# A change to a kernel

A Trainium2 kernel in Tile. Each change is traced through the code before it is run; then its result is given, and at the end why.

## The inputs

From the reference program:

~~~python
D_MODEL = 1024
BATCH = 1
SEQ = 2048
DEPTH = 2
N_MEM = 256
N_MIXERS = 2
N_A = (DEPTH + 1) // 2
N_B = DEPTH // 2
MIX_WIDTH = D_MODEL
MEM_HEADS = 4
MEM_HEAD_DIM = MIX_WIDTH // 4 // MEM_HEADS
MEM_WIDTH = MEM_HEADS * MEM_HEAD_DIM
MIXER_WIDTH = MIX_WIDTH - MEM_WIDTH
GLA_HEADS = 4
GLA_DV = MIXER_WIDTH // GLA_HEADS
GLA_DK = GLA_DV // 2
GLA_HK = GLA_HEADS * GLA_DK
GLA_GATE_RANK = 16
GLA_GATE_TAU = 16.0
GLA_CHUNK = 64
GLA_IN = 2 * GLA_HK + MIXER_WIDTH + GLA_GATE_RANK + MEM_WIDTH + MIX_WIDTH
DIL_GROUPS = ((128, 1), (512, 4), (2048, 16))
DIL_HEADS = 6
DIL_HEAD_DIM = MIXER_WIDTH // DIL_HEADS
DIL_IN = len(DIL_GROUPS) * 3 * MIXER_WIDTH + MEM_WIDTH + MIX_WIDTH
ROPE_THETA = 500000.0
ROPE_DIM = DIL_HEAD_DIM // 4
NORM_EPS = 1e-6
kernel_name = "hybrid_gla_dilated_memxattn"
_drawn_inputs = setup_inputs
def setup_inputs(seed: int = 0) -> dict:
    key = jax.random.key(seed)
    ks = jax.random.split(key, 16)
    f32 = jnp.float32
    nrm = lambda k, shape, scale: jax.random.normal(k, shape, f32) * scale
    return {
        "x": nrm(ks[0], (BATCH, SEQ, D_MODEL), 1.0),
        "mem": nrm(ks[1], (BATCH, N_MEM, D_MODEL), 1.0),
        "mem_norm_w": 1.0 + nrm(ks[2], (D_MODEL,), 0.02),
        "norm_w": 1.0 + nrm(ks[3], (DEPTH, D_MODEL), 0.02),
        "w_memkv": nrm(ks[4], (DEPTH, D_MODEL, 2 * MEM_WIDTH), D_MODEL ** -0.5),
        "w_out": nrm(ks[5], (DEPTH, MIX_WIDTH, D_MODEL), MIX_WIDTH ** -0.5),
        "w_in_a": nrm(ks[6], (N_A, D_MODEL, GLA_IN), D_MODEL ** -0.5),
        "w_gate_up": nrm(ks[7], (N_A, GLA_GATE_RANK, GLA_HK), GLA_GATE_RANK ** -0.5),
        "b_gate": nrm(ks[8], (N_A, GLA_HK), 0.1),
        "gla_norm_w": 1.0 + nrm(ks[9], (N_A, GLA_DV), 0.02),
        "w_in_b": nrm(ks[10], (N_B, D_MODEL, DIL_IN), D_MODEL ** -0.5),
        "final_norm_w": 1.0 + nrm(ks[11], (D_MODEL,), 0.02),
    }
def setup_inputs(seed=0):
    import zlib
    import numpy as np
    out = dict(_drawn_inputs(seed))
    spreads = {}
    factors = {'mem_norm_w': 8.0,
     'norm_w': 3.057,
     'b_gate': 2.872,
     'gla_norm_w': 5.984,
     'final_norm_w': 2.829}
    for name, (base, spread) in spreads.items():
        noise = np.random.default_rng([zlib.crc32(name.encode()), seed]).standard_normal(out[name].shape)
        drawn = base * np.exp(spread * noise) if base else spread * noise
        out[name] = __import__('jax').numpy.asarray(drawn.astype(out[name].dtype))
    for name, factor in factors.items():
        out[name] = (out[name] * factor).astype(out[name].dtype)
    return out
~~~

## The kernel

This version passes the check below. Parts that the changes do not touch are left out, as marked.

~~~python
import math
from contextlib import ExitStack
import concourse.bass as bass
import concourse.tile as tile
from concourse import mybir
F32 = mybir.dt.float32
F32R = mybir.dt.float32r
F16 = mybir.dt.float16
BF16 = mybir.dt.bfloat16
I32 = mybir.dt.int32
AF = mybir.ActivationFunctionType
ALU = mybir.AluOpType
AX = mybir.AxisListType
P = 128
T = 2048
D = 1024
KT = 8
NB = 16
EPS = 1e-6
HA = 4
DK = 96
# ... lines 22 to 28 left out
MANUAL = ("PE", "DVE", "Activation", "Pool")
SUMS_AT = (6, 8, 10, 12, 13, 14)
SWAP = [(i + 16) % 32 for i in range(32)]
def trunk(ctx, tc, a, out):
    nc = tc.nc
    PE, V, A, G, SY = nc.tensor, nc.vector, nc.scalar, nc.gpsimd, nc.sync
    uid = [0]
    def tl(pool, shape, dt, tag):
        uid[0] += 1
        return pool.tile(shape, dt, name=f"{tag}_{uid[0]}", tag=tag)
# ... lines 39 to 41 left out
    PS = bass.MemoryType.PSUM
    ps_mm = ctx.enter_context(pool("ps_mm", 2, space=PS))
    ps_tr = ctx.enter_context(pool("ps_tr", 2, space=PS))
    ps_g = ctx.enter_context(pool("ps_g", 2, space=PS))
    ps_o = ctx.enter_context(pool("ps_o", 1, space=PS))
    ps_x = ctx.enter_context(pool("ps_x", 1, space=PS))
    dram = ctx.enter_context(pool("dram", 1, space=bass.MemoryType.DRAM))
    cp = ctx.enter_context(pool("const", 1))
    sp = ctx.enter_context(pool("small", 4))
    stg = ctx.enter_context(pool("stg", 1))
    def bank(p_):
        return tl(p_, [P, 512], F32, p_.name)
# ... lines 54 to 58 left out
    ident = cload("ident", [P, P])
    id16 = tl(cp, [P, P], F16, "id16")
    V.tensor_copy(id16, ident)
    ones = tl(cp, [P, P], BF16, "ones")
# ... lines 63 to 65 left out
    def col(n=1):
        ncol[0] += n
        return cols[:, ncol[0] - n:ncol[0]]
    eps = col()
    G.memset(eps, EPS)
    tiny = col()
    G.memset(tiny, 2.0 ** -40)
    lscale = col()
# ... lines 74 to 76 left out
    def bcast_row(ap, n):
        return bass.AP(tensor=ap.tensor, offset=ap.offset, ap=[[0, P], [1, n]])
    def pow2(dst_s, dst_inv, src, lo, target):
        e = tl(sp, [P, 1], F32, "p2e")
        V.tensor_scalar(out=e, in0=src, scalar1=lo, scalar2=None, op0=ALU.max)
        V.tensor_scalar(out=e.bitcast(I32), in0=e.bitcast(I32), scalar1=0x7F800000,
                        scalar2=None, op0=ALU.bitwise_and)
        V.tensor_scalar(out=dst_inv, in0=e, scalar1=1.0 / target, scalar2=None, op0=ALU.mult)
        V.reciprocal(dst_s, dst_inv)
# ... lines 86 to 89 left out
    def norm_scale(raw, junk, cps, dve_sq=False):
        rm = tl(sp, [P, 2], F32, "rm")
# ... lines 92 to 98 left out
        rb = tl(sp, [P, 1], BF16, "rb")
        V.tensor_tensor(out=rb, in0=rm[:, 0:1], in1=rm[:, 1:2], op=ALU.add)
        tot = bank(cps)[:, 0:1]
        PE.matmul(tot, ones, rb, start=True, stop=True)
        s = tl(sp, [P, 1], F32, "ws")
        A.activation(out=s, in_=tot, func=AF.Ln, bias=tiny)
        A.activation(out=s, in_=s, func=AF.Exp, scale=-0.5, bias=lscale)
        V.tensor_scalar(out=s.bitcast(I32), in0=s.bitcast(I32), scalar1=0x7F800000, scalar2=None,
                        op0=ALU.bitwise_and)
        inv = col()
        V.reciprocal(inv, s)
        return s, inv
    def load_w(wt, srcs, n, invh, staging, tag, cps, dve_sq=False):
        raw = tl(staging, [P, KT, n], F32, tag)
        for c0, ap in srcs:
            m = ap.shape[1]
            v = ap.rearrange("(k p) n -> p k n", p=P)
            for k0 in (0, 4):
                SY.dma_start(raw[:, k0:k0 + 4, c0:c0 + m], v[:, k0:k0 + 4, :])
        s, inv = norm_scale(raw, [wt[:, 1, 4 * i:4 * i + 4, :].bitcast(BF16) for i in range(2)], cps, dve_sq)
        for i in range(2):
            ks = slice(4 * i, 4 * i + 4)
            A.activation(out=wt[:, 0, ks], in_=raw[:, ks], func=AF.Copy, scale=s)
            V.scalar_tensor_tensor(out=wt[:, 1, ks], in0=raw[:, ks], scalar=s, in1=wt[:, 0, ks],
                                   op0=ALU.mult, op1=ALU.subtract)
        if invh is not None:
            V.tensor_tensor(out=inv, in0=inv, in1=invh, op=ALU.mult)
        return inv
    def load_w256(ap, invh, wpool, spool=None, cps=None):
        wt = tl(wpool, [P, 2, KT, 256], F16, "w")
# ... lines 129 to 131 left out
        A.activation(out=t, in_=ss, func=AF.Ln, scale=1.0 / dim, bias=eps)
        A.activation(out=t, in_=t, func=AF.Exp, scale=-0.5)
# ... lines 134 to 137 left out
        A.activation(out=j, in_=x, func=AF.Square, accum_out=ss)
        return ss
    def split_T(src, n, emit):
        for k0 in range(0, n, 4):
            k1 = min(k0 + 4, n)
            t = bank(ps_tr)
            for k in range(k0, k1):
                PE.transpose(t[:, (k - k0) * P:(k - k0 + 1) * P], src[:, k * P:(k + 1) * P], ident)
            emit(k0, k1, t[:, :(k1 - k0) * P])
    def split_P(src, n, hl, pt):
        fl = hl.rearrange("p a n -> p (a n)")
        hi, lo = fl[:, :n], fl[:, n:2 * n]
        A.activation(out=hi, in_=src, func=AF.Copy)
# ... lines 151 to 155 left out
        PE.matmul(o, sh, mh, start=first, stop=False)
        PE.matmul(o, sh, ml, start=False, stop=False)
        PE.matmul(o, sl, mh, start=False, stop=last)
# ... lines 159 to 162 left out
    def mem_kv(i, memT, spools):
# ... lines 164 to 169 left out
        for j, w in ((0, wk), (1, wv)):
# ... lines 171 to 176 left out
            rm = tl(sp, [P, 1], BF16, "rb")
            V.tensor_reduce(out=rm, in_=t, axis=AX.X, op=ALU.max, apply_absolute_value=True)
            tot = colsum(rm)
# ... lines 180 to 199 left out
        V.tensor_scalar(out=sc, in0=iq, scalar1=invs[0], scalar2=0.125 / SQ, op0=ALU.mult, op1=ALU.mult)
# ... lines 201 to 206 left out
        A.activation(out=q2[:, :, 0, :], in_=tv, func=AF.Copy, scale=SQ)
        V.scalar_tensor_tensor(out=q2[:, :, 1, :], in0=tv, scalar=SQ, in1=q2[:, :, 0, :], op0=ALU.mult,
                               op1=ALU.subtract)
# ... lines 210 to 240 left out
    def mem_pv(mem, sd, om, po):
# ... lines 242 to 245 left out
        for hh in range(2):
            pth, ptl = ps[hh]
            for jj in range(2):
                j = hh * 2 + jj
                for m in range(2):
                    ts = slice((jj * 2 + m) * P, (jj * 2 + m + 1) * P)
# ... lines 252 to 256 left out
        V.reciprocal(den, den)
        V.tensor_scalar(out=den, in0=den, scalar1=ov, scalar2=None, op0=ALU.mult)
        A.activation(out=om, in_=o[:, 256:512], func=AF.Copy)
        V.tensor_tensor(out=om, in0=o[:, 0:256], in1=om, op=ALU.add)
        omv = om.rearrange("p (h d) -> p h d", h=4)
        V.tensor_tensor(out=omv, in0=omv, in1=den.unsqueeze(2).to_broadcast([P, 4, 64]), op=ALU.mult)
    def silu(ps, n, inv, neg, dst, wk, etag="e"):
        e = tl(wk, [P, 512], F32, etag)
        for c0 in range(0, n, 512 if len(inv) == 1 else 256):
            j = c0 // 256
            w = min(n, 512) if len(inv) == 1 else 256
            V.tensor_scalar(out=e[:, c0:c0 + w], in0=ps[:, c0:c0 + w], scalar1=neg[j], scalar2=87.0,
                            op0=ALU.mult, op1=ALU.min)
        A.activation(out=e[:, :n], in_=e[:, :n], func=AF.Exp)
        A.activation(out=e[:, :n], in_=e[:, :n], func=AF.Ln, bias=one1)
        A.activation(out=e[:, :n], in_=e[:, :n], func=AF.Exp, scale=-1.0)
        for c0 in range(0, n, 512 if len(inv) == 1 else 256):
            j = c0 // 256
            w = min(n, 512) if len(inv) == 1 else 256
            V.scalar_tensor_tensor(out=dst[:, c0:c0 + w], in0=ps[:, c0:c0 + w], scalar=inv[j],
                                   in1=e[:, c0:c0 + w], op0=ALU.mult, op1=ALU.mult)
    def neg_of(inv):
        t = col()
        V.tensor_scalar(out=t, in0=inv, scalar1=-1.0, scalar2=None, op0=ALU.mult)
        return t
    x, w_in_a, w_in_b = a["x"], a["w_in_a"], a["w_in_b"]
    hT_d = [tl(dram, [P, 2, KT, P], F16, f"hTd{b}") for b in range(NB)]
    og_d = [tl(dram, [P, 768], F32, f"ogd{b}") for b in range(NB)]
    x1_d = tl(dram, [T, D], F32, "x1d")
    o_d = [[tl(dram, [P, T], F32, f"od{h}_{g}") for g in range(3)] for h in range(6)]
    st_d = [tl(dram, [2, 3, T], F32, f"std{h}") for h in range(6)]
    f_d = [tl(dram, [4, 3, 512], F32, f"fd{h}") for h in range(6)]
    kv_d = tl(dram, [2, 4, P, 512], F16, "kvd")
    a21_d = tl(dram, [P, 2, 4, T // 2], F16, "a21d")
    s_d = {n: tl(dram, [P, 8, 2, 4, P], F16, n + "d") for n in ("S1", "S2", "S3", "S4")}
    v_d = {(hp, g, i): tl(dram, [P, 4, 2, 4, P], F16, f"vd{hp}_{g}_{i}") for hp in range(3) for g in range(3)
           for i in range(2)}
    sg_d = {h: tl(dram, [P, T], F32, f"sgd{h}") for h in range(8)}
    qm_d = [tl(dram, [P, 4, 512], F16, f"qmd{c}") for c in range(4)]
    br_d = [tl(dram, [P, 4, KT, P], F32, f"brd{c}") for c in range(4)]
    pa_ctx = ctx.enter_context(ExitStack())
    wp = pa_ctx.enter_context(pool("wpa", 5))
    ca = pa_ctx.enter_context(pool("ca", 1))
    sga = pa_ctx.enter_context(pool("sga", 1))
    cn = pa_ctx.enter_context(pool("cn", 1))
    def norm_w_scaled(i, p_, apply=True):
        nwb = tl(p_, [P, D], F32, f"nwb{i}")
        SY.dma_start(nwb, bcast_row(a["norm_w"][i], D))
        m = tl(sp, [P, 1], F32, "rm")
        V.tensor_reduce(out=m, in_=nwb, axis=AX.X, op=ALU.max, apply_absolute_value=True)
        s = tl(sp, [P, 1], F32, "ws")
        inv = col()
        pow2(s, inv, m, 2.0 ** -20, 2.0 ** 9)
        if not apply:
            s0 = col()
            V.tensor_copy(s0, s)
            return nwb, inv, s0
        V.tensor_scalar(out=nwb, in0=nwb, scalar1=s, scalar2=None, op0=ALU.mult)
        return nwb, inv
    with ExitStack() as c1:
        k1 = c1.enter_context(pool("k1", 2, "right"))
        k2 = c1.enter_context(pool("k2", 1, "right"))
        k0 = c1.enter_context(pool("k0", 1, "right"))
        w1 = c1.enter_context(pool("w1", 1, "right"))
        s1 = c1.enter_context(pool("s1", 1, "right"))
        def load_x(b):
# ... lines 323 to 351 stand in the diff
                xts[b + 1] = load_x(b + 1)
            hl = tl(k2, [P, 2, D], F16, "hl")
            ss = tl(sp, [P, 1], F32, "ss")
            A.activation(out=hl[:, 1].bitcast(BF16), in_=xt, func=AF.Square, accum_out=ss)
            yield
            r = rstd_of(ss, 1, D)
            V.scalar_tensor_tensor(out=xt, in0=xt, scalar=r, in1=nw0, op0=ALU.mult, op1=ALU.mult)
            yield
            A.activation(out=hl[:, 0], in_=xt, func=AF.Copy, scale=sh0)
            yield
            V.scalar_tensor_tensor(out=hl[:, 1], in0=xt, scalar=sh0, in1=hl[:, 0], op0=ALU.mult, op1=ALU.subtract)
            hT = tl(k1, [P, 2, KT, P], F16, "hT")
# ... lines 364 to 381 stand in the diff
            SY.dma_start(wraw[r0:r0 + 16, :], a["w_gate_up"])
            if r0 != 32:
                SY.dma_start(wraw[r0 + 16:r0 + 17, :], a["b_gate"])
# ... lines 385 to 395 stand in the diff
            G.memset(t.bitcast(F32), 0.0)
            G.memset(t[:, 16:17].bitcast(F32), 1.0)
            G.memset(t[:, 80:81].bitcast(F32), 1.0)
            gls.append(t)
        tr2 = tl(k0, [P, 2, P], F32, "tr2")
# ... lines 401 to 407 stand in the diff
        cmask = tl(k2, [P, P], I32, "cmask")
        SY.dma_start(cmask, a["cmask"])
        ATs = []
        for i in range(2):
            t = tl(k2, [P, 512], F32, f"AT{i}")
            G.memset(t, 0.0)
# ... lines 414 to 429 stand in the diff
            glT = d["glT"] = tl(k2, [96, P], F32R, "glT")
            V.tensor_copy(glT, t[:96, :P])
        def pre_v(d, j):
            if j == 0:
                d["p1"] = bank(ps_mm)
            o = d["p1"][:, j * 256:(j + 1) * 256]
            proj(o, d["hT"], (wv0, wv1)[j], 0, 256)
# ... lines 437 to 443 stand in the diff
            la = d["la"] = tl(k2, [P, 384], F32, "la")
            A.activation(out=la, in_=z[:, :384], func=AF.Abs)
            A.activation(out=la, in_=la, func=AF.Exp, scale=-1.0)
            A.activation(out=la, in_=la, func=AF.Ln, bias=one1)
            V.scalar_tensor_tensor(out=la, in0=z[:, :384], scalar=0.0, in1=la, op0=ALU.min,
                                   op1=ALU.subtract)
        def pre_la(d):
            d["lah"] = tl(k2, [P, 384], F32R, "lah")
            d["lal"] = tl(k2, [P, 384], F32R, "lal")
            A.activation(out=d["lah"], in_=d["la"], func=AF.Copy)
            V.tensor_tensor(out=d["lal"], in0=d["la"], in1=d["lah"].bitcast(F32), op=ALU.subtract)
        def pre_eb(d):
            bb = bank(ps_g)
            PE.matmul(bb[:, :384], tri, d["lah"], start=True, stop=False)
            PE.matmul(bb[:, :384], tri, d["lal"], start=False, stop=True)
            for nm, sg_ in (("enb", -1.0), ("eb", 1.0)):
                d[nm] = tl(k1, [P, 384], F32, nm)
                A.activation(out=d[nm], in_=bb[:, :384], func=AF.Exp, scale=sg_)
        def pre_elb(d):
            br = bank(ps_g)
            PE.matmul(br[:, :384], rev, d["lah"], start=True, stop=False)
            PE.matmul(br[:, :384], rev, d["lal"], start=False, stop=True)
            for h in range(HA):
                PE.matmul(br[:DK, 384 + 2 * h:386 + 2 * h], d["la"][:, h * DK:(h + 1) * DK], ind, start=True,
                          stop=True)
            d["elb"] = tl(k1, [P, 384], F32, "elb")
            d["dec"] = tl(k1, [DK, 8], F32, "dec")
            A.activation(out=d["elb"], in_=br[:, :384], func=AF.Exp)
            A.activation(out=d["dec"], in_=br[:DK, 384:392], func=AF.Exp)
        def scaled(dst, ps, inv):
            V.scalar_tensor_tensor(out=dst, in0=ps, scalar=inv, in1=dst, op0=ALU.mult, op1=ALU.mult)
        def pre_k(d):
# ... lines 476 to 490 stand in the diff
            scaled(d["eb"][:, 0:256], d["p3"][:, 0:256], iqs[:, 0:1])
        def heads(t):
            return t.rearrange("p (h n) -> p h n", h=HA)
        def gla_T(d):
            d0 = d["dec"].rearrange("p (h c) -> p h c", c=2)[:, :, 0:1].to_broadcast([DK, HA, P])
            t = bank(ps_tr)
            for h in range(HA):
                PE.transpose(t[:DK, h * P:(h + 1) * P], d["enb"][:, h * DK:(h + 1) * DK], ident)
            kT = d["kT"] = tl(k1, [DK, 512], F32, "kT")
            A.activation(out=kT, in_=t[:DK, :], func=AF.Copy)
            t = bank(ps_tr)
            for h in range(HA):
                PE.transpose(t[:DK, h * P:(h + 1) * P], d["eb"][:, h * DK:(h + 1) * DK], ident)
            qT = d["qT"] = tl(k1, [DK, 512], F32, "qT")
            A.activation(out=qT, in_=t[:DK, :], func=AF.Copy)
            qs = d["qs"] = tl(k1, [DK, 512], F32, "qs")
            V.tensor_tensor(out=heads(qs), in0=heads(t[:DK, :]), in1=d0, op=ALU.mult)
        def gla_A(d):
            am = bank(ps_g)
            for h in range(HA):
                hs_ = slice(h * P, (h + 1) * P)
                PE.matmul(am[:, hs_], d["kT"][:, hs_], d["qT"][:, hs_], start=True, stop=True)
            AT = d["AT"] = ATs[d["b"] % 2]
            V.copy_predicated(heads(AT), cmask.unsqueeze(1).to_broadcast([P, HA, P]), heads(am))
        def gla_o(d, S):
            v, elb, dec, AT, qs = (d[k] for k in ("v", "elb", "dec", "AT", "qs"))
            ob = d["ob"] = [bank(ps_o), bank(ps_x)]
            for h in range(HA):
                o = ob[h // 2][:, (h % 2) * DV:(h % 2 + 1) * DV]
                PE.matmul(o, AT[:, h * P:(h + 1) * P], v[:, h * DV:(h + 1) * DV], start=True, stop=False)
                PE.matmul(o, qs[:, h * P:(h + 1) * P], S[:, h, :], start=False, stop=True)
            Sn = tl(k1, [DK, HA, DV], F32, "S")
            for hp in range(2):
                t = bank(ps_g)
                for h in (2 * hp, 2 * hp + 1):
                    PE.matmul(t[:DK, (h % 2) * DV:(h % 2 + 1) * DV], elb[:, h * DK:(h + 1) * DK],
                              v[:, h * DV:(h + 1) * DV], start=True, stop=True)
                for h in (2 * hp, 2 * hp + 1):
                    V.scalar_tensor_tensor(out=Sn[:, h, :], in0=S[:, h, :], scalar=dec[:, 2 * h + 1:2 * h + 2],
                                           in1=t[:DK, (h % 2) * DV:(h % 2 + 1) * DV], op0=ALU.mult, op1=ALU.add)
            d["ss"] = tl(sp, [P, 4], F32, "ss4")
            oj = tl(k2, [P, DV], BF16, "oj")
            for h in range(HA):
                A.activation(out=oj, in_=ob[h // 2][:, (h % 2) * DV:(h % 2 + 1) * DV], func=AF.Square,
                             accum_out=d["ss"][:, h:h + 1])
            return Sn
        def gla_out(d):
            r4 = rstd_of(d["ss"], 4, DV)
            og = tl(k1, [P, 768], F32, "og")
            for h in range(HA):
                V.scalar_tensor_tensor(out=og[:, h * DV:(h + 1) * DV],
                                       in0=d["ob"][h // 2][:, (h % 2) * DV:(h % 2 + 1) * DV],
                                       scalar=r4[:, h:h + 1], in1=gnw, op0=ALU.mult, op1=ALU.mult)
            SY.dma_start(og_d[d["b"]], og)
        def mem_rows():
            mnw = tl(wp, [P, D], F32, "w")
            SY.dma_start(mnw, bcast_row(a["mem_norm_w"], D))
            mts = tl(sga, [P, 2, D], F32, "stg")
            for m in range(2):
                SY.dma_start(mts[:, m, :], a["mem"][m * P:(m + 1) * P, :])
            yield
            rs = []
            for m in range(2):
                ss = tl(sp, [P, 1], F32, "ss")
                A.activation(out=memT[:, 0:2].bitcast(BF16), in_=mts[:, m, :], func=AF.Square, accum_out=ss)
                yield
                rs.append(rstd_of(ss, 1, D))
            for m in range(2):
# ... lines 559 to 561 left out
                for k0_ in (0, 4):
# ... lines 563 to 565 left out
                    V.tensor_copy(memT[:, k0_:k0_ + 4, m * P:(m + 1) * P], t.rearrange("p (k n) -> p k n", n=P))
                    yield
        def mem_load(i):
            ws_ = []
            for j, sp_ in enumerate((stg, sga)):
                w = tl(sp_, [P, KT, 256], F32, "stg")
                SY.dma_start(w, a["w_memkv"][i, :, j * 256:(j + 1) * 256].rearrange("(k p) n -> p k n", p=P))
                ws_.append(w)
            return ws_
        def mem_steps(i, ws_, kv):
            invs = kvi[i]
            for j, w in enumerate(ws_):
                t = bank(ps_mm)
                for m in range(2):
                    for k in range(KT):
                        ms = slice(m * P, (m + 1) * P)
                        PE.matmul(t[:, m * 256:(m + 1) * 256], w[:, k, ms] if j == 0 else memT[:, k, ms],
                                  memT[:, k, :] if j == 0 else w[:, k, :], start=k == 0, stop=k == KT - 1)
                rm = tl(sp, [P, 1], BF16, "rb")
                V.tensor_reduce(out=rm, in_=t, axis=AX.X, op=ALU.max, apply_absolute_value=True)
                yield
                tot = colsum(rm)
                s = tl(sp, [P, 1], F32, "ws")
                inv = col()
                pow2(s, inv, tot, 2.0 ** -40, 2.0 ** 13)
                invs.append(inv)
                A.activation(out=kv[:, 2 * j, :], in_=t, func=AF.Copy, scale=s)
                V.scalar_tensor_tensor(out=kv[:, 2 * j + 1, :], in0=t, scalar=s, in1=kv[:, 2 * j, :],
                                       op0=ALU.mult, op1=ALU.subtract)
                yield
            SY.dma_start(kv_d[i].rearrange("j p n -> p j n"), kv)
        def w2_load(x):
            c0 = 1552 if x == 0 else 1808 + (x - 1) * 256
            raw = tl((stg, sga)[x % 2], [P, KT, 256], F32, "stg")
            v = w_in_a[:, c0:c0 + 256].rearrange("(k p) n -> p k n", p=P)
            for k0_ in (0, 4):
                SY.dma_start(raw[:, k0_:k0_ + 4, :], v[:, k0_:k0_ + 4, :])
            return raw
        def w2_steps(raw):
            wt = tl(wp, [P, 2, KT, 256], F16, "w")
            rm = tl(sp, [P, 2], F32, "rm")
            for i in range(2):
                ks = slice(4 * i, 4 * i + 4)
                A.activation(out=wt[:, 1, ks].bitcast(BF16), in_=raw[:, ks], func=AF.Square,
                             accum_out=rm[:, i:i + 1])
                yield
            rb = tl(sp, [P, 1], BF16, "rb")
            V.tensor_tensor(out=rb, in0=rm[:, 0:1], in1=rm[:, 1:2], op=ALU.add)
            yield
            tot = colsum(rb)
            s = tl(sp, [P, 1], F32, "ws")
            A.activation(out=s, in_=tot, func=AF.Ln, bias=tiny)
            A.activation(out=s, in_=s, func=AF.Exp, scale=-0.5, bias=lscale)
            V.tensor_scalar(out=s.bitcast(I32), in0=s.bitcast(I32), scalar1=0x7F800000, scalar2=None,
                            op0=ALU.bitwise_and)
            inv = col()
            V.reciprocal(inv, s)
            V.tensor_tensor(out=inv, in0=inv, in1=invh0, op=ALU.mult)
            yield
            for i in range(2):
                ks = slice(4 * i, 4 * i + 4)
                A.activation(out=wt[:, 0, ks], in_=raw[:, ks], func=AF.Copy, scale=s)
                yield
                V.scalar_tensor_tensor(out=wt[:, 1, ks], in0=raw[:, ks], scalar=s, in1=wt[:, 0, ks],
                                       op0=ALU.mult, op1=ALU.subtract)
            w2.append((wt, inv))
        blk = [dict(b=b) for b in range(NB)]
# ... lines 633 to 658 stand in the diff
        xts[2] = load_x(2)
        for _ in ga_steps(2):
            pass
        memT = tl(s1, [P, KT, NMEM], F32, "stg")
        kvi = [[], []]
        act = []
        def tick(k=1):
            for _ in range(k):
                if act:
                    if next(act[0], 0) is not None:
                        act.pop(0)
        c1.enter_context(tc.manual_schedule(engines={getattr(mybir.EngineType, e_) for e_ in MANUAL}))
        kvr = w2r = None
        for b in range(NB):
            n = blk_hT(b + 2) if b + 2 < NB else None
            m = blk[b + 1] if b + 1 < NB else None
            if b + 3 < NB:
                act.insert(0, ga_steps(b + 3))
            if b == 0:
                act.append(mem_rows())
            if b in (2, 11):
                kvr = mem_load(b // 11)
            if b == 3:
                kvs = mem_steps(0, kvr, tl(wp, [P, 4, 512], F16, "w"))
            if w2r is not None:
                act.append(w2_steps(w2r))
            w2r = w2_load(b - 5) if 5 <= b < 10 else None
            S = gla_o(blk[b], S)
            if b in (4, 5, NB - 1):
                next(kvs)
            if n:
                pre_gl(n)
            gla_out(blk[b])
            if n:
                pre_v(n, 0)
                pre_glT(n)
                tick(2)
                pre_v(n, 1)
                pre_z(n)
                pre_v_out(n)
            else:
                if b == NB - 2:
                    kvs = mem_steps(1, kvr, tl(k1, [P, 4, 512], F16, "x"))
                next(kvs)
# ... lines 703 to 705 left out
            if n:
                pre_la(n)
# ... lines 708 to 711 left out
            if n:
                pre_qk(n)
                tick(2)
                pre_eb(n)
                pre_k_out(n, "enb")
                pre_q(n)
                tick(2)
                pre_elb(n)
                pre_k_out(n, "elb")
                pre_qk_out(n)
                pre_q_out(n)
            if b in (3, 4):
                next(kvs)
# ... lines 725 to 733 left out
    with ExitStack() as c2:
# ... lines 735 to 741 left out
        V.tensor_scalar(out=bmix, in0=bmix, scalar1=14.0, scalar2=None, op0=ALU.mult)
        bv = tl(sp, [P, 1], F32, "rm")
        V.tensor_scalar(out=bv, in0=kvi[0][1], scalar1=2.0 ** 14, scalar2=None, op0=ALU.mult)
        V.tensor_tensor(out=bmix, in0=bv, in1=bmix, op=ALU.max)
        mhs = ((stg, "stg"), (sga, "stg"))
        def a2_q(b):
            hT = tl(k1, [P, 2, KT, P], F16, "hT")
# ... lines 749 to 770 left out
        def a2_branch(b, om, sg, st):
# ... lines 772 to 784 left out
            def emit(k0, k1_, t):
                hi = bT[:, 0, k0:k1_, :].rearrange("p k n -> p (k n)")
                A.activation(out=hi, in_=t, func=AF.Copy)
                V.tensor_tensor(out=bT[:, 1, k0:k1_, :].rearrange("p k n -> p (k n)"), in0=t, in1=hi,
                                op=ALU.subtract)
            split_T(sg, KT, emit)
            return bT
        def a2_out(b, bT, it):
            cj = tl(sp, [P, 4], F32, "cj")
            V.tensor_scalar(out=cj, in0=iwo, scalar1=it, scalar2=None, op0=ALU.mult)
            xt = tl(k1, [P, D], F32, "x")
# ... lines 796 to 806 left out
        def a2_h2(b, xt):
# ... lines 808 to 817 left out
            def emit(k0, k1_, t):
                tv = t.rearrange("p (k n) -> p k n", n=P)
                hi = h2T[:, 0, k0:k1_, b * P:(b + 1) * P]
                A.activation(out=hi, in_=tv, func=AF.Copy)
                V.tensor_tensor(out=h2T[:, 1, k0:k1_, b * P:(b + 1) * P], in0=tv, in1=hi, op=ALU.subtract)
# ... lines 823 to 854 left out
        hT, om = a2_q(0)
        for j in range(4):
            wt = tl(wo_p, [P, 2, KT, 256], F16, f"wo{j}")
# ... lines 858 to 866 left out
        xt = None
        for b in range(NB):
            bT = a2_branch(b, om, gt[0], gt[1])
            it = gt[2]
            if b + 1 < NB:
                hT, om = a2_q(b + 1)
# ... lines 873 to 878 left out
            xt = xo
# ... lines 880 to 896 left out
    wp = c3.enter_context(pool("wpb", 6))
# ... lines 898 to 908 left out
        for k0 in (0, 4):
            SY.dma_start(d["raw"][:, k0:k0 + 4, j * P:(j + 1) * P], v[:, k0:k0 + 4, :])
    def pair_sq(d):
        d["w"] = [tl(wp, [P, 2, KT, P], F16, "w") for _ in range(d["m"])]
        d["rm"] = tl(sp, [P, 2], F32, "rm")
        for j in range(d["m"]):
            A.activation(out=d["w"][j][:, 1].bitcast(BF16), in_=d["raw"][:, :, j * P:(j + 1) * P], func=AF.Square,
                         accum_out=d["rm"][:, j:j + 1])
    def pair_sum(d, cps, common=False):
        n = d["n"] = 1 if common else d["m"]
        rb = tl(sp, [P, n], BF16, f"rb{n}")
        if common:
            V.tensor_tensor(out=rb, in0=d["rm"][:, 0:1], in1=d["rm"][:, 1:2], op=ALU.add)
        else:
            V.tensor_copy(rb, d["rm"][:, 0:n])
        tot = bank(cps)[:, 0:n]
        PE.matmul(tot, ones, rb, start=True, stop=True)
        d["sc"] = tl(sp, [P, n], F32, f"ws{n}")
        A.activation(out=d["sc"], in_=tot, func=AF.Ln, bias=tiny)
        A.activation(out=d["sc"], in_=d["sc"], func=AF.Exp, scale=-0.5, bias=lscale)
    def pair_scale(d):
        n, m, s = d["n"], d["m"], d["sc"]
        V.tensor_scalar(out=s.bitcast(I32), in0=s.bitcast(I32), scalar1=0x7F800000, scalar2=None,
                        op0=ALU.bitwise_and)
        inv = col(n)
        V.reciprocal(inv, s)
        V.tensor_scalar(out=inv, in0=inv, scalar1=invh1, scalar2=None, op0=ALU.mult)
# ... lines 936 to 942 left out
        A.activation(out=d["w"][j][:, 0], in_=d["raw"][:, :, j * P:(j + 1) * P], func=AF.Copy, scale=d["s"][j])
    def pair_lo(d, j):
        w = d["w"][j]
        V.scalar_tensor_tensor(out=w[:, 1], in0=d["raw"][:, :, j * P:(j + 1) * P], scalar=d["s"][j], in1=w[:, 0],
                               op0=ALU.mult, op1=ALU.subtract)
# ... lines 948 to 963 left out
    with ExitStack() as cv:
        cv.enter_context(tc.manual_schedule(engines={mybir.EngineType.PE}))
# ... lines 966 to 1004 left out
        COMBOS = ("B11", "T2", "T1", "T3", "B21", "T4", "B22")
        def set_raw(c0):
            raw = tl(stg, [P, KT, 256], F32, "stg")
# ... lines 1008 to 1016 left out
            V.tensor_tensor(out=d["inv"], in0=d["inv"], in1=invh1, op=ALU.mult)
# ... lines 1018 to 1031 left out
        def sblock(w, cc, sc, side, done):
            ops = {"A11": (0, 0), "A12": (0, 1), "A22": (1, 1), "S3": (1, 0)}
            def product(i, an):
                o = mm_bank()
                wt = w[COMBOS[i]]
# ... lines 1037 to 1069 left out
        def out_v(u, h, c, t):
            g = u[1]
            vh = tl(vv_, [P, 2, 512], F16, "vh")
            hi, lo = fold(vh[:, 0], g), fold(vh[:, 1], g)
# ... lines 1074 to 1137 left out
            V.scalar_tensor_tensor(out=sg, in0=t, scalar=wg4["inv"][0], in1=e, op0=ALU.mult, op1=ALU.mult)
# ... lines 1139 to 1178 left out
        after = None
        for n, (kind, key, c0) in enumerate(sets):
            if kind == "v":
                fsc[key] = col()
                V.tensor_scalar(out=fsc[key], in0=cur["inv"], scalar1=1.0 / SQ, scalar2=None, op0=ALU.mult)
# ... lines 1184 to 1228 left out
    c4.enter_context(tc.manual_schedule(engines={mybir.EngineType.PE}))
# ... lines 1230 to 1248 left out
    def evac(t, j, c, g, dst, X):
        r0 = 64 * (c // 2) + 32 * j
        A.activation(out=X[r0:r0 + 32, :], in_=t[0:32, :], func=AF.Copy)
        hi = gdst(dst[:, 0, :], g, c)
        A.activation(out=hi, in_=perm(t, g), func=AF.Copy, scale=SQ)
        V.scalar_tensor_tensor(out=gdst(dst[:, 1, :], g, c), in0=perm(t, g), scalar=SQ, in1=hi, op0=ALU.mult,
                               op1=ALU.subtract)
# ... lines 1256 to 1260 left out
        V.tensor_tensor(out=X, in0=X, in1=rope[0][:, cs], op=ALU.mult)
        return W
    def rope_b(g, X, W):
        V.tensor_tensor(out=W, in0=X, in1=W, op=ALU.add)
        A.activation(out=fold(X.bitcast(F16)[:, 0:512], g), in_=perm(W, g), func=AF.Copy, scale=SQ)
    def rope_c(c, g, dsts, X, W):
        hl = X.bitcast(F16).rearrange("p (a n) -> p a n", a=2)
        hi, lo = fold(hl[:, 0], g), fold(hl[:, 1], g)
        V.scalar_tensor_tensor(out=lo, in0=perm(W, g), scalar=SQ, in1=hi, op0=ALU.mult, op1=ALU.subtract)
# ... lines 1270 to 1274 left out
    def att_scores(hd, step, mid=None):
# ... lines 1276 to 1288 left out
        ws = []
        at = 0
        slots = []
        for jj, j in enumerate(js):
# ... lines 1293 to 1296 left out
            ks = slice((j + 1 - w) * P, (j + 1) * P)
# ... lines 1298 to 1306 left out
        V.tensor_scalar(out=st[:, jc:jc + 2], in0=mx, scalar1=nsc, scalar2=LSP, op0=ALU.mult, op1=ALU.add)
# ... lines 1308 to 1310 left out
        for jj, j in enumerate(js):
            p_ = pm[:, at:at + ws[jj] * P]
            at += ws[jj] * P
            A.activation(out=p_, in_=p_, func=AF.Exp, scale=sc, bias=st[:, jc + jj:jc + jj + 1],
                         accum_out=st[:, ns + jc + jj:ns + jc + jj + 1])
# ... lines 1316 to 1370 left out
    def prep_load(h, c=None):
        n = P if c is None else 32
        l0 = 0 if c is None else 32 * c
        nm = tl(gk, [16, 3, P], F32, "nm")[:, :, 0:n]
# ... lines 1375 to 1378 left out
    def prep_mix(d):
        h, c, n, nm, dn = d
        mn = tl(gk, [16, P], F32, "mn")[:, 0:n]
        V.tensor_tensor(out=mn, in0=nm[:, 0, :], in1=nm[:, 1, :], op=ALU.min)
        V.tensor_tensor(out=mn, in0=mn, in1=nm[:, 2, :], op=ALU.min)
        for g in range(3):
            V.tensor_tensor(out=nm[:, g, :], in0=mn, in1=nm[:, g, :], op=ALU.subtract)
        A.activation(out=nm, in_=nm, func=AF.Exp)
        return h, c, n, nm, dn, mn
    def prep_out(h, c, n, nm, dn, mn):
        V.tensor_tensor(out=dn, in0=dn, in1=nm, op=ALU.mult)
        V.tensor_tensor(out=mn, in0=dn[:, 0, :], in1=dn[:, 1, :], op=ALU.add)
        V.tensor_tensor(out=mn, in0=mn, in1=dn[:, 2, :], op=ALU.add)
# ... lines 1392 to 1422 left out
        V.tensor_tensor(out=fb[:, 0], in0=o0.rearrange("p (l q) -> p q l", q=16),
                        in1=fb[:, 0], op=ALU.mult)
# ... lines 1425 to 1431 left out
        V.tensor_tensor(out=acc, in0=acc, in1=fb[:, 2], op=ALU.add)
        V.tensor_tensor(out=acc, in0=acc, in1=fb[:, 1], op=ALU.add)
        sv = sg.rearrange("p (l q) -> p q l", q=16)
        V.tensor_tensor(out=sv, in0=acc, in1=sv, op=ALU.mult)
# ... lines 1436 to 1444 left out
        V.tensor_scalar(out=e, in0=t, scalar1=gneg5, scalar2=87.0, op0=ALU.mult, op1=ALU.min)
        A.activation(out=e, in_=e, func=AF.Exp)
# ... lines 1447 to 1489 left out
    with ExitStack() as c5:
        c5.enter_context(tc.manual_schedule(engines={getattr(mybir.EngineType, e_) for e_ in MANUAL}))
        chunk = None
        for s in range(NS):
            n, e = divmod(s, 8)
            def mid():
                if chunk:
                    evac(*chunk)
# ... lines 1498 to 1579 left out
    xts = []
# ... lines 1581 to 1590 left out
    def w_split(x, j, kh):
        ks = slice(4 * kh, 4 * kh + 4)
# ... lines 1593 to 1616 left out
    def load_x(p_):
        fs.setdefault(p_, dict(p=p_, t={})).update(x=xts[p_ % 4], ss=tl(sp, [P, 4], F32, "ss4"), n=0, e=tl(pk, [P, D], BF16, "pm"))
        SY.dma_start(fs[p_]["x"], x1v[p_])
# ... lines 1620 to 1641 left out
    def f_fin(d, parts):
# ... lines 1643 to 1645 left out
        ts = slice(d["p"] % 4 * P, (d["p"] % 4 + 1) * P)
# ... lines 1647 to 1651 left out
        A.activation(out=d["e"][:, cs], in_=d["x"][:, cs], func=AF.Square,
                     accum_out=d["ss"][:, d["n"]:d["n"] + 1])
        d["n"] += 1
    def f_end(d, w=D):
        tot = tl(sp, [P, 1], F32, "ss")
        V.tensor_reduce(out=tot, in_=d["ss"][:, :d["n"]], axis=AX.X, op=ALU.add)
        r = rstd_of(tot, 1, D)
        xt = d["x"]
# ... lines 1660 to 1822 left out
~~~

## The check

Each version is built for the chip and then run in the instruction-level simulator with its race detector on. The run must end, and the outputs must be finite and agree with the reference within bounds. A version can fail by a data race, a semaphore race, a deadlock, NaN or inf, wrong values, a read of memory that it has not written, or a refusal by the build. The simulator fills memory that was never written with NaN and refuses most reads of bytes that still belong to an earlier tile. Tile gives a tile its slot at its first write; tiles of one tag take their slots in the order in which the code first writes them, while other ready work may be reordered; a deadlock over slots is found when the kernel is built. The race detector takes semaphore waits and drains, with what follows from them, as order. Queue order serves between TensorE's matmuls and transposes, except in the row-tile case below; on another engine it does not order a compute instruction's write after an earlier compute instruction's read, whatever the distance. It also counts as data races, when nothing orders them, two engines on one PSUM bank and 32-partition quadrant, reads included; two matmuls from different row tiles of one tiling mode into one bank and quadrant; and two Pool instructions in which different Q7 cores both read or both write the same 16 partitions, the cores being counted from each operand's start partition. A wait on an engine's compute instruction covers its earlier compute instructions. Most reads of SBUF or PSUM bytes last written under another tensor's name are refused, padding included.

## Change 1, to the kernel above

~~~diff
--- before.py
+++ after.py
@@ -323,29 +323,85 @@
             xt = tl(k1, [P, D], F32, "x")
             SY.dma_start(xt, x[b * P:(b + 1) * P, :])
             return xt
-        def lw1(c0, n, spool, tag="stg"):
-            wt = tl(w1, [P, 2, KT, n], F16, f"w1_{c0}")
-            return wt, load_w(wt, [(0, w_in_a[:, c0:c0 + n])], n, invh0, spool, tag, ps_x, c0 != 1280)
-        xts = {0: load_x(0)}
-        nw0, invh0, sh0 = norm_w_scaled(0, k0, False)
-        def ga(b):
+        def ga_head(b, mid=None):
             xt = xts.pop(b)
-            if b > 0 and b + 1 < NB:
-                xts[b + 1] = load_x(b + 1)
             hl = tl(k2, [P, 2, D], F16, "hl")
             ss = tl(sp, [P, 1], F32, "ss")
             A.activation(out=hl[:, 1].bitcast(BF16), in_=xt, func=AF.Square, accum_out=ss)
             r = rstd_of(ss, 1, D)
+            if mid:
+                mid()
             V.scalar_tensor_tensor(out=xt, in0=xt, scalar=r, in1=nw0, op0=ALU.mult, op1=ALU.mult)
+            yield
             hT = tl(k1, [P, 2, KT, P], F16, "hT")
-            def emit(k0, k1_, t):
-                hi = hT[:, 0, k0:k1_, :].rearrange("p k n -> p (k n)")
-                A.activation(out=hi, in_=t, func=AF.Copy, scale=sh0)
-                V.scalar_tensor_tensor(out=hT[:, 1, k0:k1_, :].rearrange("p k n -> p (k n)"), in0=t,
-                                       scalar=sh0, in1=hi, op0=ALU.mult, op1=ALU.subtract)
-            split_T(xt, KT, emit)
+            ts = []
+            for k0_ in (0, 4):
+                t = bank(ps_tr)
+                for k in range(k0_, k0_ + 4):
+                    PE.transpose(t[:, (k - k0_) * P:(k - k0_ + 1) * P], xt[:, k * P:(k + 1) * P], ident)
+                ts.append(t)
+            his = [hT[:, 0, k0_:k0_ + 4, :].rearrange("p k n -> p (k n)") for k0_ in (0, 4)]
+            los = [hT[:, 1, k0_:k0_ + 4, :].rearrange("p k n -> p (k n)") for k0_ in (0, 4)]
+            A.activation(out=his[0], in_=ts[0], func=AF.Copy, scale=sh0)
+            yield
+            V.scalar_tensor_tensor(out=los[0], in0=ts[0], scalar=sh0, in1=his[0], op0=ALU.mult, op1=ALU.subtract)
+            A.activation(out=his[1], in_=ts[1], func=AF.Copy, scale=sh0)
+            yield
+            V.scalar_tensor_tensor(out=los[1], in0=ts[1], scalar=sh0, in1=his[1], op0=ALU.mult, op1=ALU.subtract)
             SY.dma_start(hT_d[b], hT)
-            return hT
+            hTs[b] = hT
+        def lw1_raw(c0, n, spool, tag="stg"):
+            raw = tl(spool, [P, KT, n], F32, tag)
+            v = w_in_a[:, c0:c0 + n].rearrange("(k p) n -> p k n", p=P)
+            for k0_ in (0, 4):
+                SY.dma_start(raw[:, k0_:k0_ + 4, :], v[:, k0_:k0_ + 4, :])
+            return dict(raw=raw, wt=tl(w1, [P, 2, KT, n], F16, f"w1_{c0}"))
+        def lw1_sq(d):
+            raw, wt = d["raw"], d["wt"]
+            rm = d["rm"] = tl(sp, [P, 2], F32, "rm")
+            A.activation(out=wt[:, 1, 0:4].bitcast(BF16), in_=raw[:, 0:4], func=AF.Square, accum_out=rm[:, 0:1])
+            V.tensor_tensor_reduce(out=wt[:, 1, 4:8].bitcast(BF16), in0=raw[:, 4:8], in1=raw[:, 4:8], scale=1.0,
+                                   scalar=0.0, op0=ALU.mult, op1=ALU.add, accum_out=rm[:, 1:2])
+        def lw1_sum(d):
+            rb = tl(sp, [P, 1], BF16, "rb")
+            V.tensor_tensor(out=rb, in0=d["rm"][:, 0:1], in1=d["rm"][:, 1:2], op=ALU.add)
+            tot = bank(ps_x)[:, 0:1]
+            PE.matmul(tot, ones, rb, start=True, stop=True)
+            s = d["s"] = tl(sp, [P, 1], F32, "ws")
+            A.activation(out=s, in_=tot, func=AF.Ln, bias=tiny)
+            A.activation(out=s, in_=s, func=AF.Exp, scale=-0.5, bias=lscale)
+        def lw1_scale(d):
+            s = d["s"]
+            V.tensor_scalar(out=s.bitcast(I32), in0=s.bitcast(I32), scalar1=0x7F800000, scalar2=None,
+                            op0=ALU.bitwise_and)
+            d["inv"] = col()
+            V.reciprocal(d["inv"], s)
+            V.tensor_tensor(out=d["inv"], in0=d["inv"], in1=invh0, op=ALU.mult)
+        def lw1_hi(d, i):
+            ks = slice(4 * i, 4 * i + 4)
+            A.activation(out=d["wt"][:, 0, ks], in_=d["raw"][:, ks], func=AF.Copy, scale=d["s"])
+        def lw1_lo(d, i):
+            ks = slice(4 * i, 4 * i + 4)
+            V.scalar_tensor_tensor(out=d["wt"][:, 1, ks], in0=d["raw"][:, ks], scalar=d["s"], in1=d["wt"][:, 0, ks],
+                                   op0=ALU.mult, op1=ALU.subtract)
+        def lw1_steps(d):
+            lw1_sq(d)
+            yield
+            lw1_sum(d)
+            lw1_scale(d)
+            yield
+            for i in range(2):
+                lw1_hi(d, i)
+                lw1_lo(d, i)
+                yield
+        hTs, xts = {}, {0: load_x(0)}
+        nw0 = tl(k0, [P, D], F32, "nwb0")
+        SY.dma_start(nw0, bcast_row(a["norm_w"][0], D))
+        d2 = lw1_raw(1280, 272, s1)
+        xts[1] = load_x(1)
+        nmx = tl(sp, [P, 1], F32, "rm")
+        nws = tl(sp, [P, 1], F32, "ws")
+        invh0, sh0 = col(), col()
         def ga_steps(b):
             xt = xts.pop(b)
             if b + 1 < NB:
@@ -364,18 +420,6 @@
             SY.dma_start_transpose(hT.rearrange("p a k n -> p (a k) n"), hl.rearrange("p a n -> p (a n)"))
             SY.dma_start(hT_d[b], hT)
             hTs[b] = hT
-        wv2, iv2 = lw1(1280, 272, s1)
-        hTs = {0: ga(0)}
-        xts[1] = load_x(1)
-        hTs[1] = ga(1)
-        wv0, iv0 = lw1(768, 256, stg)
-        wv1, iv1 = lw1(1024, 256, sga)
-        wk1, ik1 = lw1(512, 256, wp, "w")
-        wqk, iqk = lw1(256, 256, wp, "w")
-        wq0, iq0 = lw1(0, 256, wp, "w")
-        iqs = col(2)
-        for j, i_ in ((0, iq0), (1, iqk)):
-            V.tensor_scalar(out=iqs[:, j:j + 1], in0=i_, scalar1=DK ** -0.5, scalar2=None, op0=ALU.mult)
         wraw = tl(k0, [96, 384], F32, "wraw")
         G.memset(wraw, 0.0)
         for r0 in (0, 32, 64):
@@ -385,11 +429,14 @@
         gnw = tl(k2, [P, DV], F32, "gnw")
         SY.dma_start(gnw, bcast_row(a["gla_norm_w"][0], DV))
         bmix = col()
-        V.tensor_reduce(out=bmix, in_=gnw, axis=AX.X, op=ALU.max, apply_absolute_value=True)
+        def setup_g():
+            V.tensor_reduce(out=bmix, in_=gnw, axis=AX.X, op=ALU.max, apply_absolute_value=True)
         wgu = tl(k0, [96, 384], F32R, "wgu")
-        A.activation(out=wgu, in_=wraw, func=AF.Copy)
-        V.tensor_tensor(out=wgu[64:96, :], in0=wraw[64:96, :], in1=wgu[64:96, :].bitcast(F32),
-                        op=ALU.subtract)
+        def setup_w():
+            A.activation(out=wgu, in_=wraw, func=AF.Copy)
+            V.tensor_tensor(out=wgu[64:96, :], in0=wraw[64:96, :], in1=wgu[64:96, :].bitcast(F32),
+                            op=ALU.subtract)
+            V.tensor_copy(tr3, tr2)
         gls = []
         for i in range(2):
             t = tl(k0, [P, 96], F32R, f"gl{i}")
@@ -401,7 +448,6 @@
         SY.dma_start(tr2[:, 0], a["tri"])
         SY.dma_start(tr2[:, 1], a["rev"])
         tr3 = tl(k0, [P, 2, P], F32R, "tr3")
-        V.tensor_copy(tr3, tr2)
         tri, rev = tr3[:, 0], tr3[:, 1]
         ind = tl(k0, [P, 2], F32, "ind")
         SY.dma_start(ind, a["ind"])
@@ -414,16 +460,19 @@
             ATs.append(t)
         S = tl(k1, [DK, HA, DV], F32, "S")
         G.memset(S, 0.0)
+        d0, d1 = lw1_raw(768, 256, stg), lw1_raw(1024, 256, sga)
+        dk, dqk, dq = (lw1_raw(c0, 256, wp, "w") for c0 in (512, 256, 0))
+        wv2, wv0, wv1, wk1, wqk, wq0 = (d["wt"] for d in (d2, d0, d1, dk, dqk, dq))
         def pre_gl(d):
             v = d["v"] = tl(k1, [P, 768], F32, "v")
             p0 = bank(ps_mm)
             proj(p0[:, :272], d["hT"], wv2, 0, 272)
             gl = d["gl"] = gls[d["b"] % 2]
-            A.activation(out=gl[:, 0:16], in_=p0[:, 256:272], func=AF.Copy, scale=iv2)
-            V.scalar_tensor_tensor(out=gl[:, 32:48], in0=p0[:, 256:272], scalar=iv2,
+            A.activation(out=gl[:, 0:16], in_=p0[:, 256:272], func=AF.Copy, scale=d2["inv"])
+            V.scalar_tensor_tensor(out=gl[:, 32:48], in0=p0[:, 256:272], scalar=d2["inv"],
                                    in1=gl[:, 0:16].bitcast(F32), op0=ALU.mult, op1=ALU.subtract)
             V.tensor_copy(gl[:, 64:80], gl[:, 0:16].bitcast(F32))
-            A.activation(out=v[:, 512:768], in_=p0[:, :256], func=AF.Copy, scale=iv2)
+            A.activation(out=v[:, 512:768], in_=p0[:, :256], func=AF.Copy, scale=d2["inv"])
         def pre_glT(d):
             t = bank(ps_tr)
             PE.transpose(t[:96, :P], d["gl"].bitcast(F32), ident)
@@ -437,7 +486,7 @@
         def pre_v_out(d):
             for j in range(2):
                 A.activation(out=d["v"][:, j * 256:(j + 1) * 256], in_=d["p1"][:, j * 256:(j + 1) * 256],
-                             func=AF.Copy, scale=(iv0, iv1)[j])
+                             func=AF.Copy, scale=(d0, d1)[j]["inv"])
         def pre_z(d):
             z = bank(ps_g)
             PE.matmul(z[:, :384], d["glT"], wgu, start=True, stop=True)
@@ -476,15 +525,15 @@
             d["p2"] = bank(ps_mm)
             proj(d["p2"][:, 0:256], d["hT"], wk1, 0, 256)
         def pre_k_out(d, nm):
-            scaled(d[nm][:, 128:384], d["p2"][:, 0:256], ik1)
+            scaled(d[nm][:, 128:384], d["p2"][:, 0:256], dk["inv"])
         def pre_qk(d):
             d["p3"] = bank(ps_mm)
             proj(d["p3"][:, 256:512], d["hT"], wqk, 0, 256)
         def pre_qk_out(d):
             p3 = d["p3"]
-            scaled(d["enb"][:, 0:128], p3[:, 384:512], iqk)
+            scaled(d["enb"][:, 0:128], p3[:, 384:512], dqk["inv"])
             scaled(d["eb"][:, 256:384], p3[:, 256:384], iqs[:, 1:2])
-            scaled(d["elb"][:, 0:128], p3[:, 384:512], iqk)
+            scaled(d["elb"][:, 0:128], p3[:, 384:512], dqk["inv"])
         def pre_q(d):
             proj(d["p3"][:, 0:256], d["hT"], wq0, 0, 256)
         def pre_q_out(d):
@@ -633,26 +682,79 @@
         def blk_hT(b):
             blk[b]["hT"] = hTs.pop(b)
             return blk[b]
-        for b in range(2):
-            pre_gl(blk_hT(b))
-            pre_glT(blk[b])
-            pre_z(blk[b])
-            pre_la(blk[b])
-            pre_eb(blk[b])
-            pre_elb(blk[b])
-        for b in range(2):
-            for j in range(2):
-                pre_v(blk[b], j)
-            pre_v_out(blk[b])
+        start = ExitStack()
+        start.enter_context(tc.manual_schedule(engines={getattr(mybir.EngineType, e_) for e_ in MANUAL}))
+        wst = []
+        def wn(k=1):
+            for _ in range(k):
+                if wst:
+                    if next(wst[0], 0) is not None:
+                        wst.pop(0)
+        def nw_max():
+            V.tensor_reduce(out=nmx, in_=nw0, axis=AX.X, op=ALU.max, apply_absolute_value=True)
+        g0, g1 = ga_head(0, nw_max), ga_head(1)
+        next(g0)
+        pow2(nws, invh0, nmx, 2.0 ** -20, 2.0 ** 9)
+        V.tensor_copy(sh0, nws)
+        lw1_sq(d2)
+        next(g0)
+        lw1_sum(d2)
+        next(g0)
+        lw1_scale(d2)
+        lw1_hi(d2, 0)
+        next(g0, 0)
+        lw1_lo(d2, 0)
+        lw1_hi(d2, 1)
+        lw1_lo(d2, 1)
+        next(g1)
+        wst.append(lw1_steps(d0))
+        wn()
+        pre_gl(blk_hT(0))
+        setup_w()
+        next(g1)
+        next(g1)
+        next(g1, 0)
+        pre_glT(blk[0])
+        pre_z(blk[0])
+        wn()
+        pre_gl(blk_hT(1))
+        pre_la(blk[0])
+        wn(2)
+        pre_eb(blk[0])
+        pre_v(blk[0], 0)
+        wst += [lw1_steps(d1), lw1_steps(dk), lw1_steps(dqk), lw1_steps(dq)]
+        wn(2)
+        pre_glT(blk[1])
+        pre_elb(blk[0])
+        pre_z(blk[1])
+        wn(2)
+        pre_v(blk[0], 1)
+        pre_la(blk[1])
+        pre_v_out(blk[0])
+        wn(2)
+        pre_v(blk[1], 0)
+        pre_eb(blk[1])
+        wn(2)
+        pre_v(blk[1], 1)
+        setup_g()
+        pre_v_out(blk[1])
+        wn(2)
+        pre_elb(blk[1])
         for b in range(2):
             pre_k(blk[b])
+            wn(2)
             for nm in ("enb", "elb"):
                 pre_k_out(blk[b], nm)
+        wn(20)
+        iqs = col(2)
+        for j, i_ in ((0, dq["inv"]), (1, dqk["inv"])):
+            V.tensor_scalar(out=iqs[:, j:j + 1], in0=i_, scalar1=DK ** -0.5, scalar2=None, op0=ALU.mult)
         for b in range(2):
             pre_qk(blk[b])
             pre_q(blk[b])
             pre_qk_out(blk[b])
             pre_q_out(blk[b])
+        start.close()
         w2, wo = [], []
         gla_T(blk[0])
         gla_A(blk[0])
~~~

### Trace

1. The diff, hunk by hunk:
 - Hunk 1 replaces `ga` by the generator `ga_head` (tags "hl", "hT", "ss", two `ps_tr` banks). It splits `lw1` into `lw1_raw/sq/sum/scale/hi/lo` plus the generator `lw1_steps`, and allocates `nw0`, `d2`, `nmx`, `nws`, `invh0`, `sh0`.
 - Hunk 2 removes the serial calls of `ga` and `lw1`, and `iqs`.
 - Hunks 3 and 4 move the `bmix` reduction, the `wgu` writes and the `tr3` copy into `setup_g` and `setup_w`.
 - Hunk 5 issues `lw1_raw` for c0 = 768, 1024, 512, 256 and 0 (stg, sga and three wp slots) and changes the `iv2` readers to `d2["inv"]`.
 - Hunks 6 and 7 change the other scale readers to `["inv"]` entries.
 - Hunk 8 puts the startup of blocks 0 and 1 under `manual_schedule` for PE, DVE, Activation and Pool. It paces the weights by `wn` and closes with `start.close()`.

2. `ga_head` order. `g0` yields after the normalising multiply, after `his[0]` and after `his[1]`, so three `next(g0)` and `next(g0, 0)` finish it and set `hTs[0]`. `nw_max` runs through `mid` before the first yield, and `pow2(nws, invh0, nmx, ...)` and `V.tensor_copy(sh0, nws)` follow. `his[0]` reads `sh0` only in the second `next(g0)`. Outside `pow2`, `invh0` is read first in `lw1_scale(d2)`, later still. Both are written before they are read. `g1` gets one `next`, then two, then `next(g1, 0)`, so `hTs[1]` exists before `pre_gl(blk_hT(1))`.

3. Do the `ps_tr` banks block in issue order? `g0` holds both, and its last reader `los[1]` is issued before the second `next(g1)` transposes anything. `g1` again takes two and finishes before `pre_glT(blk[0])` takes one. No holder waits for a later instruction, so this closes.

4. `ps_mm` has two slots: p0(0), p0(1), p1(0), p1(1), p2(0), p2(1), p3(0), p3(1). p1(0) is opened at `pre_v(blk[0], 0)`, after both p0 banks have had their readers issued, and is drained by `pre_v_out(blk[0])`. p1(1) opens after that. At most two are alive. `ps_x` has one slot; each `lw1_sum` writes `tot`, and its only reader, the Ln activation, comes at once. `ps_g`: z(0), bb(0), br(0), z(1), bb(1), br(1), each with its readers issued in the same function.

5. Single-slot k2 tiles. `la` of block 0 is last read in `pre_elb(blk[0])` by the `ind` matmuls, and `la` of block 1 is first written in `pre_z(blk[1])`, issued after it. `lah` and `lal` of block 1 come in `pre_la(blk[1])`, also after. `glT` of block 1 is written after `pre_z(blk[0])`. Closed, with no slot cycle in the printed order.

6. Raw loads: d2 uses s1, d0 stg, d1 sga, and dk, dqk and dq use three of the five "w" slots. `memT`, on s1's "stg", is first written much later. `lw1_raw` creates `wt` in w1 with tags `w1_1280` and so on, one slot each, as `lw1` did, so space does not grow. The `wt` tiles get no data from the DMA; only `lw1_sq`, `lw1_hi` and `lw1_lo` write them.

7. Constants: `setup_w` fills `wgu` and `tr3` before `pre_z(blk[0])` and `pre_eb(blk[0])`. `gls` memsets stand earlier. `setup_g` fills `bmix` before the later phase uses it. `iqs` is written after `wn(20)`, before `pre_qk_out`. These close.

8. Now the pacing. `lw1_steps` takes these calls: call 1 `lw1_sq`; call 2 `lw1_sum` and `lw1_scale`; call 3 `lw1_hi(d, 0)` and `lw1_lo(d, 0)`; call 4 the same for i = 1, then a yield; call 5 finds the generator ended and returns the default 0. Because `next(wst[0], 0) is not None` is then true, `wst.pop(0)` runs, and that call spends one trip of the `for _ in range(k)` loop without touching the next weight. Each weight therefore costs five trips.

9. d0 by hand: `wn()` after the append is call 1. `wn()` after `pre_z(blk[0])` is call 2. `wn(2)` after `pre_la(blk[0])` is calls 3 and 4. `pre_v(blk[0], 0)` then reads `wv0`, complete in hi and lo for k = 0..7. It holds.

10. Is `wv1` complete before `pre_v(blk[0], 1)`? After `wst += [lw1_steps(d1), ...]` the list is [d0, d1, dk, dqk, dq], with d0 still at its head.
 - First `wn(2)`: trip 1 pops d0, trip 2 is d1 call 1 (`lw1_sq`).
 - `pre_glT(blk[1])`, `pre_elb(blk[0])` and `pre_z(blk[1])` advance nothing.
 - Second `wn(2)`: d1 call 2 (sum and scale), d1 call 3 (hi and lo of ks = 0:4).
 - `pre_v(blk[0], 1)` is issued now: `proj(o, d["hT"], (wv0, wv1)[j], 0, 256)` with j = 1.
 - Third `wn(2)`, after `pre_v_out(blk[0])`: d1 call 4 (ks = 4:8), then the pop.
 The second half of the weight is produced after the projection that consumes it.

11. What lies in `wv1` at that read? `wt[:, 0, 0:4]` and `wt[:, 1, 0:4]` hold the split weight. `wt[:, 1, 4:8]` holds the bf16 squares that `lw1_sq` left as junk. `wt[:, 0, 4:8]` has had no writer: `lw1_sq` touches only index 1, and `lw1_hi(d, 1)` has not been issued. The body of `proj` is left out; its arguments carry the whole `wt` and no k range, and the contraction is D = 1024 = 8 x 128, so a full projection needs k = 4..7 of both halves.

12. Could Tile order the read behind the late write? Dependencies come from accesses in trace order: the matmul stands first, so the later `lw1_hi(d1, 1)` becomes a write after a read and waits for the matmul. PE is also in `MANUAL`, so its order is the written one. On every schedule the matmul reads 4 x 256 fp16 elements per partition, 2 KiB, never written under that tile's name. The single slot of tag `w1_1024` has no other tile in the printed code, so the bytes are the simulator's NaN fill, and p1(0) would carry NaN into `v[:, 256:512]`.

13. Remaining weights. After the third `wn(2)`, the one after `pre_eb(blk[1])` gives dk calls 1 and 2, and the one after `pre_v_out(blk[1])` gives calls 3 and 4. `pre_k(blk[0])` then finds `wk1` complete. `pre_v(blk[1], 1)` comes after d1 finished. Two `wn(2)` beside `pre_k` pop dk and advance dqk to call 3, and `wn(20)` finishes dqk and dq before `pre_qk`. Only block 0's second v projection is early.

14. Weighing: slots, banks and constants close in the printed lines. The read of `wv1[:, 0, 4:8]` before `lw1_hi(d1, 1)` is certain, early and independent of schedule. The first failure is forecast as this read of unwritten memory. NaN is its consequence and the nearest alternative label; junk squares in the lo half would be wrong values besides.

Verdict before the run: it reads memory that it has not written, or goes out of bounds (chance of passing: 3 in 100).

### Result

The version read memory that it had not written, or went out of bounds.

~~~text
RuntimeError: Attempt to read data for sbuf tensor w1_1024_130_274 (id: 32) accessed memory that's uninitialized
~~~

## Trying a fix

Step 10 found it: the message's w1_1024 tile is wv1, the wt of lw1_raw(1024, 256, sga), read by pre_v(blk[0], 1) before call 4 of d1. The pop of d0 spends one trip, so the preceding wn(2) needs a third.

~~~diff
--- before.py
+++ after.py
@@ -728,5 +728,5 @@
         pre_elb(blk[0])
         pre_z(blk[1])
-        wn(2)
+        wn(3)
         pre_v(blk[0], 1)
         pre_la(blk[1])
~~~

Trips after pre_z(blk[1]) are now d1 calls 2, 3 and 4, so both halves of wv1 stand before its projection. Later trips move up by one: dk finishes and is popped before pre_k(blk[0]), and wn(20) still completes dqk and dq. No tile is added, and weights still use ps_x and the small tags one after another. The remaining risk is an order fault in left-out lines that the early read hid. Chance of passing: 82 in 100.

The patched version passed the check.

The run confirms that a third trip before `pre_v(blk[0], 1)` closes the read, and that no fault in left-out lines stood behind it under this check; the patched version was not run on a chip. The patch cures the order and keeps the paced startup. It gives up only the later place of one step: `lw1_hi(d1, 1)` and `lw1_lo(d1, 1)` are now issued before that projection, and the steps after them move up by one trip. No other printed place needs mending.

## Why change 1 failed

The rule, from the check's text: for most reads, bytes must be written under the tile's name before the read. Before the change `load_w` wrote both halves of each weight in full before any projection was traced, so no reader of these weights depended on a count of steps.

A chip would be harmed (not run): it would multiply by stale SBUF bytes and by the squares in `wt[:, 1, 4:8]`, giving wrong v values.

The trace in hindsight. Step 10 decided it, on the count of five trips from step 8. Steps 11 and 12 rested on the left-out body of `proj` for the claim that k = 4..7 is read; the failing run and the pass of the patched version, which moves that write ahead of the projection and the later weight steps up by one trip, support it. The first result also settles that the read is met before any NaN output. The slot and bank closures of steps 3 to 6 had already held at the build, where a deadlock over slots is found; the patched version keeps those lines and passed.

To carry over. When straight-line setup is split into generators advanced by a counted stepper, count the trips, including the one that only ends a generator after a trailing `yield`, up to each consumer of the tile being filled.
